# RMS-norm statistics: the last tile's squares are summed on the vector engine instead of by extra PE matmuls

A Trainium2 kernel in raw Bass, reviewed for correctness before it was run.

## The reference

~~~python
import jax, jax.numpy as jnp
from jax import lax
import numpy as np
D_MODEL = 1024
BATCH = 1
SEQ = 512
DEPTH = 2
N_A_LAYERS = DEPTH // 2
N_B_LAYERS = DEPTH - N_A_LAYERS
EPS = 1e-5
N_MOD = 9
D_FF = 2816
FFN_HALF = 0.5
SSM_EXPAND = 2
D_INNER = SSM_EXPAND * D_MODEL
SSM_HEADDIM = 64
SSM_HEADS = D_INNER // SSM_HEADDIM
SSM_GROUPS = 8
SSM_STATE = 128
CONV_WIDTH = 4
CHUNK = 128
CONV_DIM = D_INNER + 2 * SSM_GROUPS * SSM_STATE
IN_PROJ_DIM = D_INNER + CONV_DIM + SSM_HEADS
ATT_HEADS = 16
KV_HEADS = 4
HEAD_DIM = 64
WINDOW = 128
kernel_name = "yoco_mamba2_swa_sink_macaron_adaln"
def rmsnorm(x, w):
    xf = x.astype(jnp.float32)
    y = xf * lax.rsqrt(jnp.mean(xf * xf, axis=-1, keepdims=True) + EPS)
    return (y * w.astype(jnp.float32)).astype(x.dtype)
def modulate(h, shift, scale):
    return h * (1 + scale[:, None, :]) + shift[:, None, :]
def swiglu(h, w_gu, w_down):
    g, u = jnp.split(h @ w_gu, 2, axis=-1)
    return (jax.nn.silu(g) * u) @ w_down
def causal_dwconv(u, w, b):
    y = lax.conv_general_dilated(u, w[:, None, :], window_strides=(1,),
                                 padding=[(CONV_WIDTH - 1, 0)],
                                 dimension_numbers=("NWC", "WIO", "NWC"),
                                 feature_group_count=u.shape[-1])
    return y + b
def ssd_scan(x, dt, A, Bm, Cm):
    b, l, h, p = x.shape
    g, n = Bm.shape[-2:]
    r = h // g
    nc = l // CHUNK
    X = (x * dt[..., None]).reshape(b, nc, CHUNK, g, r, p)
    a = jnp.moveaxis((dt * A).reshape(b, nc, CHUNK, g, r), 2, -1)
    a_cs = jnp.cumsum(a, axis=-1)
    Bc = Bm.reshape(b, nc, CHUNK, g, n)
    Cc = Cm.reshape(b, nc, CHUNK, g, n)
    idx = jnp.arange(CHUNK)
    causal = idx[:, None] >= idx[None, :]
    seg = a_cs[..., :, None] - a_cs[..., None, :]
    Lmat = jnp.exp(jnp.where(causal, seg, -jnp.inf))
    CB = jnp.einsum("bclgn,bcsgn->bcgls", Cc, Bc)
    y_diag = jnp.einsum("bcgrls,bcsgrp->bclgrp", CB[:, :, :, None] * Lmat, X)
    decay_to_end = jnp.exp(a_cs[..., -1:] - a_cs)
    chunk_states = jnp.einsum("bclgn,bcgrl,bclgrp->bcgrpn", Bc, decay_to_end, X)
    chunk_decay = jnp.exp(a_cs[..., -1])
    def step(state, inp):
        s_c, d_c = inp
        return state * d_c[..., None, None] + s_c, state
    init = jnp.zeros((b, g, r, p, n), jnp.float32)
    _, prev = lax.scan(step, init, (jnp.moveaxis(chunk_states, 1, 0),
                                    jnp.moveaxis(chunk_decay, 1, 0)))
    prev = jnp.moveaxis(prev, 0, 1)
    y_off = jnp.einsum("bclgn,bcgrpn,bcgrl->bclgrp", Cc, prev, jnp.exp(a_cs))
    return (y_diag + y_off).reshape(b, l, h, p)
def mamba2_mixer(h, w_in, conv_w, conv_b, dt_bias, a_log, d_skip, norm_w, w_out):
    b, l, _ = h.shape
    f32 = jnp.float32
    z, xbc, dt = jnp.split(h @ w_in, [D_INNER, D_INNER + CONV_DIM], axis=-1)
    xbc = jax.nn.silu(causal_dwconv(xbc, conv_w, conv_b))
    xs, Bm, Cm = jnp.split(xbc, [D_INNER, D_INNER + SSM_GROUPS * SSM_STATE], axis=-1)
    dt = jax.nn.softplus(dt.astype(f32) + dt_bias.astype(f32))
    A = -jnp.exp(a_log.astype(f32))
    xs_h = xs.astype(f32).reshape(b, l, SSM_HEADS, SSM_HEADDIM)
    y = ssd_scan(xs_h, dt, A,
                 Bm.astype(f32).reshape(b, l, SSM_GROUPS, SSM_STATE),
                 Cm.astype(f32).reshape(b, l, SSM_GROUPS, SSM_STATE))
    y = y + d_skip.astype(f32)[:, None] * xs_h
    y = y.reshape(b, l, D_INNER) * jax.nn.silu(z.astype(f32))
    yg = y.reshape(b, l, SSM_GROUPS, D_INNER // SSM_GROUPS)
    yg = yg * lax.rsqrt(jnp.mean(yg * yg, axis=-1, keepdims=True) + EPS)
    y = yg.reshape(b, l, D_INNER) * norm_w.astype(f32)
    return y.astype(h.dtype) @ w_out
def to_bands(t):
    b, l = t.shape[:2]
    nb = l // WINDOW
    blocks = t.reshape(b, nb, WINDOW, *t.shape[2:])
    prev = jnp.pad(blocks[:, :-1], ((0, 0), (1, 0)) + ((0, 0),) * (blocks.ndim - 2))
    return jnp.concatenate([prev, blocks], axis=2)
def shared_kv(x, norm_w, shift, scale, w_kv, b_kv):
    b, l, _ = x.shape
    h = modulate(rmsnorm(x, norm_w), shift, scale)
    k, v = jnp.split(h @ w_kv + b_kv, 2, axis=-1)
    k = k.reshape(b, l, KV_HEADS, HEAD_DIM)
    v = v.reshape(b, l, KV_HEADS, HEAD_DIM)
    return to_bands(k), to_bands(v)
def swa_sink_attention(h, k_band, v_band, w_q, b_q, sinks, w_o, b_o):
    b, l, _ = h.shape
    nb = l // WINDOW
    r = ATT_HEADS // KV_HEADS
    f32 = jnp.float32
    q = (h @ w_q + b_q).reshape(b, nb, WINDOW, KV_HEADS, r, HEAD_DIM)
    s = jnp.einsum("bnqkrd,bnskd->bkrnqs", q.astype(f32), k_band.astype(f32)) * HEAD_DIM ** -0.5
    qpos = jnp.arange(WINDOW)[:, None] + WINDOW
    kpos = jnp.arange(2 * WINDOW)[None, :]
    local = (kpos <= qpos) & (kpos > qpos - WINDOW)
    mask = local[None] & ((jnp.arange(nb)[:, None, None] > 0) | (kpos[None] >= WINDOW))
    logits = jnp.where(mask, s, -jnp.inf)
    sink = sinks.astype(f32).reshape(1, KV_HEADS, r, 1, 1)
    m = jnp.maximum(jnp.max(logits, axis=-1), sink)
    p = jnp.exp(logits - m[..., None])
    denom = jnp.sum(p, axis=-1) + jnp.exp(sink - m)
    probs = (p / denom[..., None]).astype(v_band.dtype)
    o = jnp.einsum("bkrnqs,bnskd->bnqkrd", probs, v_band)
    return o.reshape(b, l, ATT_HEADS * HEAD_DIM) @ w_o + b_o
def setup_inputs(seed: int = 0) -> dict:
    key = jax.random.key(seed)
    ks = jax.random.split(key, 32)
    f32 = jnp.float32
    nrm = lambda k, shape, s: jax.random.normal(k, shape, f32) * s
    D = D_MODEL
    dt0 = jnp.exp(jax.random.uniform(ks[10], (N_A_LAYERS, SSM_HEADS), f32,
                                     np.log(1e-3), np.log(1e-1)))
    dt_bias = dt0 + jnp.log(-jnp.expm1(-dt0))
    return {
        "x": nrm(ks[0], (BATCH, SEQ, D), 1.0),
        "c": nrm(ks[1], (BATCH, D), 1.0),
        "ffn_norm_w": 1.0 + nrm(ks[2], (DEPTH, 2, D), 0.02),
        "ffn_w_gu": nrm(ks[3], (DEPTH, 2, D, 2 * D_FF), D ** -0.5),
        "ffn_w_down": nrm(ks[4], (DEPTH, 2, D_FF, D), D_FF ** -0.5),
        "mod_w": nrm(ks[5], (DEPTH, D, N_MOD * D), 0.5 * D ** -0.5),
        "mod_b": nrm(ks[6], (DEPTH, N_MOD * D), 0.02),
        "mix_norm_w": 1.0 + nrm(ks[7], (DEPTH, D), 0.02),
        "ssm_w_in": nrm(ks[8], (N_A_LAYERS, D, IN_PROJ_DIM), D ** -0.5),
        "ssm_conv_w": nrm(ks[9], (N_A_LAYERS, CONV_WIDTH, CONV_DIM), CONV_WIDTH ** -0.5),
        "ssm_conv_b": nrm(ks[11], (N_A_LAYERS, CONV_DIM), 0.02),
        "ssm_dt_bias": dt_bias,
        "ssm_a_log": jnp.log(jax.random.uniform(ks[12], (N_A_LAYERS, SSM_HEADS), f32, 1.0, 16.0)),
        "ssm_d": 1.0 + nrm(ks[13], (N_A_LAYERS, SSM_HEADS), 0.1),
        "ssm_norm_w": 1.0 + nrm(ks[14], (N_A_LAYERS, D_INNER), 0.02),
        "ssm_w_out": nrm(ks[15], (N_A_LAYERS, D_INNER, D), D_INNER ** -0.5),
        "kv_norm_w": 1.0 + nrm(ks[16], (D,), 0.02),
        "kv_mod_w": nrm(ks[17], (D, 2 * D), 0.5 * D ** -0.5),
        "kv_mod_b": nrm(ks[18], (2 * D,), 0.02),
        "w_kv": nrm(ks[19], (D, 2 * KV_HEADS * HEAD_DIM), D ** -0.5),
        "b_kv": nrm(ks[20], (2 * KV_HEADS * HEAD_DIM,), 0.02),
        "attn_w_q": nrm(ks[21], (N_B_LAYERS, D, ATT_HEADS * HEAD_DIM), D ** -0.5),
        "attn_b_q": nrm(ks[22], (N_B_LAYERS, ATT_HEADS * HEAD_DIM), 0.02),
        "attn_sinks": nrm(ks[23], (N_B_LAYERS, ATT_HEADS), 0.5),
        "attn_w_o": nrm(ks[24], (N_B_LAYERS, ATT_HEADS * HEAD_DIM, D), (ATT_HEADS * HEAD_DIM) ** -0.5),
        "attn_b_o": nrm(ks[25], (N_B_LAYERS, D), 0.02),
        "final_norm_w": 1.0 + nrm(ks[26], (D,), 0.02),
    }
def reference(x, c, ffn_norm_w, ffn_w_gu, ffn_w_down, mod_w, mod_b, mix_norm_w,
              ssm_w_in, ssm_conv_w, ssm_conv_b, ssm_dt_bias, ssm_a_log, ssm_d,
              ssm_norm_w, ssm_w_out, kv_norm_w, kv_mod_w, kv_mod_b, w_kv, b_kv,
              attn_w_q, attn_b_q, attn_sinks, attn_w_o, attn_b_o, final_norm_w):
    c_act = jax.nn.silu(c)
    k_band = v_band = None
    for i in range(DEPTH):
        if i == N_A_LAYERS:
            kv_shift, kv_scale = jnp.split(c_act @ kv_mod_w + kv_mod_b, 2, axis=-1)
            k_band, v_band = shared_kv(x, kv_norm_w, kv_shift, kv_scale, w_kv, b_kv)
        mod = c_act @ mod_w[i] + mod_b[i]
        sh1, sc1, g1, shm, scm, gm, sh2, sc2, g2 = jnp.split(mod, N_MOD, axis=-1)
        h = modulate(rmsnorm(x, ffn_norm_w[i, 0]), sh1, sc1)
        x = x + FFN_HALF * g1[:, None, :] * swiglu(h, ffn_w_gu[i, 0], ffn_w_down[i, 0])
        h = modulate(rmsnorm(x, mix_norm_w[i]), shm, scm)
        if i < N_A_LAYERS:
            j = i
            y = mamba2_mixer(h, ssm_w_in[j], ssm_conv_w[j], ssm_conv_b[j], ssm_dt_bias[j],
                             ssm_a_log[j], ssm_d[j], ssm_norm_w[j], ssm_w_out[j])
        else:
            j = i - N_A_LAYERS
            y = swa_sink_attention(h, k_band, v_band, attn_w_q[j], attn_b_q[j],
                                   attn_sinks[j], attn_w_o[j], attn_b_o[j])
        x = x + gm[:, None, :] * y
        h = modulate(rmsnorm(x, ffn_norm_w[i, 1]), sh2, sc2)
        x = x + FFN_HALF * g2[:, None, :] * swiglu(h, ffn_w_gu[i, 1], ffn_w_down[i, 1])
    return rmsnorm(x, final_norm_w)
_drawn_inputs = setup_inputs
def setup_inputs(seed=0):
    import zlib
    import numpy as np
    out = dict(_drawn_inputs(seed))
    spreads = {}
    factors = {'ffn_norm_w': 8.0,
     'mix_norm_w': 6.58,
     'ssm_conv_b': 21.217,
     'ssm_d': 200.0,
     'ssm_norm_w': 26.613,
     'kv_norm_w': 21.356,
     'kv_mod_b': 8.0,
     'b_kv': 64.0,
     'attn_b_q': 8.0,
     'attn_sinks': 200.0,
     'attn_b_o': 64.0,
     'final_norm_w': 23.397}
    for name, (base, spread) in spreads.items():
        noise = np.random.default_rng([zlib.crc32(name.encode()), seed]).standard_normal(out[name].shape)
        drawn = base * np.exp(spread * noise) if base else spread * noise
        out[name] = __import__('jax').numpy.asarray(drawn.astype(out[name].dtype))
    for name, factor in factors.items():
        out[name] = (out[name] * factor).astype(out[name].dtype)
    return out
~~~

## The kernel before

This version passed the check below.

Parts that the change does not touch are left out, as marked.

~~~python
from contextlib import ExitStack
import concourse.bass as bass
from concourse import mybir
F32 = mybir.dt.float32
F32R = mybir.dt.float32r
ALU = mybir.AluOpType
ACT = mybir.ActivationFunctionType
AX = mybir.AxisListType
P = 128
D = 1024
T = 512
DT = D // P
FF = 2816
FT = FF // P
DIN = 2048
HEADS, GROUPS, HPG, HDIM = 32, 8, 4, 64
NCH = T // P
KV, QH = 4, 16
EPS = 1e-5
MASKED = -3.0e38
RING = 4
ONE = 1
SLAB = 8 * P
GU_SLABS = 2 * FT
DOWN_SPJ = 3
FFN_SLABS = GU_SLABS + DOWN_SPJ * DT
IN_SLABS = 6 * GROUPS
OUT_SLABS = 2 * DT
KV_SLABS = 4
Q_SLABS = DT
O_SLABS = DT
S_FFN0 = 0
S_IN = S_FFN0 + FFN_SLABS
S_OUT = S_IN + IN_SLABS
S_FFN1 = S_OUT + OUT_SLABS
S_KV = S_FFN1 + FFN_SLABS
S_FFN2 = S_KV + KV_SLABS
S_Q = S_FFN2 + FFN_SLABS
S_O = S_Q + Q_SLABS
S_FFN3 = S_O + O_SLABS
SLABS = S_FFN3 + FFN_SLABS
(M_SH1A, M_SC1A, M_G1A, M_SHMA, M_SCMA, M_GMA, M_SH2A, M_SC2A, M_G2A, M_KVSH, M_KVSC,
 M_SH1B, M_SC1B, M_G1B, M_SHMB, M_SCMB, M_GMB, M_SH2B, M_SC2B, M_G2B) = range(20)
NMOD = 20
MOD_FIRST = 2
MOD_GU = GU_SLABS // 8
MOD_DOWN = 4
MOD_FFN = MOD_GU + MOD_DOWN
COLS = {}
# ... lines 50 to 55 left out
NCOLS = _at
SSM_CONV = GROUPS * 4 * 5
NSSM = SSM_CONV + 16 + 16
NROWS_S = 2 * HEADS
NROWS_A = KV * HDIM + QH
FIRST_LINE = 1248
def trunk(nc, w_stream, w_mod, w_first, w_dt, x_in, c_in, c_32_in, cols_in, ssm_cols_in, ssm_rows_in, att_rows_in, out):
    ctx = ExitStack()
    with ctx:
        def sem(name):
            return ctx.enter_context(nc.semaphore(name))
        def sb(stack, name, shape, dt=F32):
            return stack.enter_context(nc.sbuf_tensor(name, shape, dt))
# ... lines 69 to 149 left out
        bank = [ctx.enter_context(nc.psum_tensor(f"bank{i}", [P, T], F32)) for i in range(8)]
# ... lines 151 to 181 left out
            s = l % RING
            dve.wait_ge(w_hi, 4 * b4 + l + 1)
            nc.vector.tensor_tensor(w_lo_sb[:, s, 0:width], raw[:, s, 0:width], w_hi_sb[:, s, 0:width],
                                    ALU.subtract).then_inc(w_lo, 1)
        def product3(ps, s_hi, s_lo, m_hi, m_lo, start, stop):
            nc.tensor.matmul(ps, s_hi, m_hi, start=start, stop=False)
            nc.tensor.matmul(ps, s_hi, m_lo, start=False, stop=False)
            return nc.tensor.matmul(ps, s_lo, m_hi, start=False, stop=stop)
        def use_slab(pe, b4, l, ps, m_hi, m_lo, k0=0, tiles=8, ktiles=8, ready=None):
            s = l % RING
            pe.wait_ge(w_lo, 4 * b4 + l + 1)
            for k in range(tiles):
                if ready is not None:
                    ready(k0 + k)
                w = slice(k * P, (k + 1) * P)
                mm = product3(ps, w_hi_sb[:, s, w], w_lo_sb[:, s, w], m_hi[:, k0 + k, :], m_lo[:, k0 + k, :],
                              k0 + k == 0, k0 + k == ktiles - 1)
            mm.then_inc(slab_used, 1)
        half = (slice(0, T // 2), slice(T // 2, T))
        h_before = (0, 8, 24, 40, 56, 64, 80)
        PAIR = 5
        def x_before(st):
            return 9 * (st - 1) + (st > PAIR)
        def ss_before(st):
            return 9 * (st - 1) - 2 * (st > PAIR)
        def last_half(st, hf):
            return 8 + hf * (2 if st == PAIR else 1)
        def rs_before(st):
            return 4 * st - 2 if st else 0
        def use_pair_half(pe, b4, l, banks, m_hi, m_lo, hf, ready=None, stat=None):
            for k in range(8):
                if k == 6 and stat is not None:
                    stat_tensor(pe, stat, 1)
                if ready is not None:
                    ready(8 * hf + k)
                w = slice(k * P, (k + 1) * P)
                for q in range(2):
                    s = l + q
                    if k == 0:
                        pe.wait_ge(w_lo, 4 * b4 + s + 1)
                    mm = product3(banks[q][:, half[hf]], w_hi_sb[:, s, w], w_lo_sb[:, s, w],
                                  m_hi[:, k, half[hf]], m_lo[:, k, half[hf]], k == 0, k == 7)
                    if k == 7 and hf == 1:
                        mm.then_inc(slab_used, 1)
        def use_pair(pe, b4, l, banks, m_hi, m_lo, ready=None):
            for k in range(8):
# ... lines 228 to 230 left out
                for q in range(2):
# ... lines 232 to 236 left out
                    if k == 7:
                        mm.then_inc(slab_used, 1)
        def mod_block(dve, v, j, first=False):
            if first:
                dve.wait_ge(first_loaded[8 * v + j], 16)
# ... lines 242 to 245 left out
            to = mod[:, bass.ds(v, 1), j:j + 1].rearrange("p v j -> p (v j)")
            nc.vector.scalar_tensor_tensor(w, w, 1.0, c_row[:, :], ALU.mult, ALU.mult, accum_out=to).then_inc(mod_step, 1)
        def mod_collect(dve, v):
            dve.wait_ge(mod_step, 8 * v + 8)
            b = cols[:, COLS["modb"][0]:COLS["modb"][1]].rearrange("p (v j) -> p v j", j=DT)
            nc.vector.tensor_tensor(mod[:, v, :], mod[:, v, :], b[:, v, :], ALU.add).then_inc(mod_col, 1)
        def load_mod(sp, m, slot, first=False):
            if not first:
                sp.wait_ge(mod_step, m - 1)
            sp.dma_start(mod_raw[:, slot, :], w_mod[m]).then_inc(mod_loaded[slot], 16)
        def square(act, st, j):
            act.wait_ge(x_ready, x_before(st) + j + 1)
            nc.scalar.activation(tmp[:, 0, :], x[:, j, :], ACT.Square).then_inc(sq_ready, 1)
        def square_half(act, st, hf):
            act.wait_ge(x_ready, x_before(st) + last_half(st, hf))
            nc.scalar.activation(tmp[:, 0, half[hf]], x[:, DT - 1, half[hf]], ACT.Square).then_inc(sq_ready, 1)
        def pair_square_half(act, hf):
            act.wait_ge(x_ready, x_before(PAIR) + 7 + 2 * hf)
            nc.scalar.activation(c_row[:, half[hf]], x[:, DT - 2, half[hf]], ACT.Square).then_inc(sq_ready, 1)
        def clear_sum(dve):
            nc.vector.memset(sumsq[:, :], 0.0)
            nc.vector.memset(tmp[:, 0, :], 0.0).then_inc(ss_step, 1)
        def add_square(dve, st, j):
            dve.wait_ge(sq_ready, ONE + x_before(st) + j)
            dve.wait_ge(ss_step, ss_before(st) + j + 1)
            nc.vector.tensor_tensor(sumsq[:, :], sumsq[:, :], tmp[:, 0, :], ALU.add).then_inc(ss_step, 1)
        def stat_tensor(pe, st, hf):
            pe.wait_ge(ss_step, ss_before(st + 1))
            if hf == 1:
                pe.wait_ge(rs_step, rs_before(st) + 1)
            nc.tensor.matmul(bank[6][:, half[hf]], ones[:, :], sumsq[:, half[hf]], start=True, stop=False)
            pe.wait_ge(sq_ready, ONE + x_before(st) + last_half(st, hf))
            if st == PAIR:
                nc.tensor.matmul(bank[6][:, half[hf]], ones[:, :], c_row[:, half[hf]], start=False, stop=False)
            nc.tensor.matmul(bank[6][:, half[hf]], ones[:, :], tmp[:, 0, half[hf]], start=False,
                             stop=True).then_inc(stat_done, 1)
        def rstd_scalar(act, st, hf=None):
            at = slice(0, T) if hf is None else half[hf]
            done = 2 * (hf or 0) + rs_before(st)
            act.wait_ge(stat_done, done // 2 + 1)
            nc.scalar.activation(rstd[:, at], bank[6][:, at], ACT.Ln, bias=eps[:, 0:1], scale=1.0 / D).then_inc(rs_step, 1)
            act.wait_ge(rs_step, done + 1)
            nc.scalar.activation(rstd[:, at], rstd[:, at], ACT.Exp, scale=-0.5).then_inc(rs_step, 1)
        def columns_vector(dve, count, sc, w):
            nc.vector.scalar_tensor_tensor(scale_col[:, :], mod[:, sc, :], 1.0, w, ALU.add, ALU.mult).then_inc(col_step, 1)
            dve.wait_ge(col_step, count)
        def norm_tile(j, hf):
            if hf is None:
                return tmp[:, j % 2, :]
            return (tmp[:, 0, half[0]], tmp[:, 1, half[0]], tmp[:, 1, half[1]])[j % 3]
        def norm_vector(dve, st, hs, sh, hi, lo, hf=None, between=None):
            at = slice(0, T) if hf is None else half[hf]
            h0 = h_before[hs] + 8 * (hf or 0)
            depth = 2 if hf is None else 3
            def rest(j):
                dve.wait_ge(h_hi_ready, h0 + j + 1)
                nc.vector.scalar_tensor_tensor(lo[:, j, at], norm_tile(j, hf), mod[:, sh, j:j + 1], hi[:, j, at],
                                               ALU.add, ALU.subtract).then_inc(h_lo_ready, 1)
            dve.wait_ge(rs_step, rs_before(st) + (4 if hf == 1 or hf is None and st else 2))
            for j in range(DT):
# ... lines 306 to 323 left out
        def first_norm_vector(dve):
# ... lines 325 to 362 left out
            def rest(j):
                dve.wait_ge(h_hi_ready, j + 1)
                nc.vector.scalar_tensor_tensor(h_lo[:, j, :], norm_tile(j, None), mod[:, M_SH1A, j:j + 1], h_hi[:, j, :],
                                               ALU.add, ALU.subtract).then_inc(h_lo_ready, 1)
            for v in (M_SC1A, M_SH1A):
                sum_of(v, 0)
# ... lines 369 to 371 left out
            for b in range(DT // 2):
# ... lines 373 to 384 left out
                if b == 1:
                    prep_lo(dve, 0, 2)
                    prep_lo(dve, 0, 3)
        def turn_over_scalar(act, st, hs, sh, hi, n1, late=False):
            def between(j):
                if j == 0 and late:
# ... lines 391 to 395 left out
                if j == 4:
                    square_half(act, st, 1)
                if j == DT - 1:
                    if not late:
                        prep_hi(act, n1 // 4, 2)
                    prep_hi(act, n1 // 4, 3)
                    log_tables()
            rstd_scalar(act, st, 0)
            norm_scalar(act, hs, sh, hi, 0, between)
            rstd_scalar(act, st, 1)
            norm_scalar(act, hs, sh, hi, 1)
        def turn_over_vector(dve, st, hs, sh, hi, lo, n1, gate, late=False):
            def between(j):
                if j == 2 and late:
                    prep_lo(dve, n1 // 4, 1)
                if j == 2 and st == PAIR:
                    dve.wait_ge(slab_used, RING + n1 - 1)
                    pair_update_half(dve, 1)
                if j == 4:
                    dve.wait_ge(slab_used, RING + n1)
                    update_half(dve, bank[7], gate, 1)
            norm_vector(dve, st, hs, sh, hi, lo, 0, between)
            prep_lo(dve, n1 // 4, 2)
            prep_lo(dve, n1 // 4, 3)
            norm_vector(dve, st, hs, sh, hi, lo, 1)
        def pair_update_half(dve, hf):
            j = DT - 2
            nc.vector.scalar_tensor_tensor(x[:, j, half[hf]], bank[4][:, half[hf]], mod[:, M_GMB, j:j + 1],
                                           x[:, j, half[hf]], ALU.mult, ALU.add).then_inc(x_ready, 1)
        def update_half(dve, ps, gate, hf):
            nc.vector.scalar_tensor_tensor(x[:, DT - 1, half[hf]], ps[:, half[hf]], gate, x[:, DT - 1, half[hf]],
                                           ALU.mult, ALU.add).then_inc(x_ready, 1)
        def widths(l, spj):
            return 6 * P if spj == DOWN_SPJ and l % spj == spj - 1 else SLAB
        def last_tile_tensor(pe, n, spj, ps, m_hi, m_lo, ktiles, st, stat_after):
            for hf in range(2):
                for s in range(spj):
                    r = (n + s) % RING
                    if hf == 0:
                        pe.wait_ge(w_lo, n + s + 1)
                    for k in range(8 * s, min(8 * s + 8, ktiles)):
                        w = slice((k - 8 * s) * P, (k - 8 * s + 1) * P)
                        mm = product3(ps[hf][:, half[hf]], w_hi_sb[:, r, w], w_lo_sb[:, r, w],
# ... lines 439 to 445 left out
        def project_tensor(pe, n0, ktiles, spj, m_hi, m_lo, ready, st, stat_after):
            for j in range(DT - 1):
                if spj == 1 and j > 1:
                    pe.wait_ge(x_ready, x_before(st) + j - 1)
                for s in range(spj):
                    use_slab(pe, n0 // 4, j * spj + s, bank[4 + j % 2][:, :], m_hi, m_lo, 8 * s,
                             min(8, ktiles - 8 * s), ktiles, ready if j == 0 else None)
            if spj == 1:
                pe.wait_ge(x_ready, x_before(st) + DT - 2)
            last_tile_tensor(pe, n0 + spj * (DT - 1), spj, (bank[5], bank[7]), m_hi, m_lo, ktiles, st, stat_after)
        def log_tables():
            nc.scalar.preload_act_table_set("natural_log")
        def silu_tables():
            nc.scalar.preload_act_table_set("silu_and_others")
        def project_scalar(act, n0, spj, st, last=False):
            log_tables()
            for j in range(DT):
# ... lines 463 to 472 left out
        def project_vector(dve, n0, spj, gate, st, last=False, mod0=None):
            clear_sum(dve)
            for j in range(DT):
                v = None if mod0 is None else mod0 + j // 2
                at = 5 * (j % 2)
                for s in range(spj):
                    if v is not None:
                        mod_block(dve, v, at + s)
                    l = j * spj + s + 2
                    if last and l >= DT * spj:
                        continue
                    if j < DT - 1 or l < spj * j + RING:
                        prep_lo(dve, n0 // 4, l, widths(l, spj))
                if v is not None:
                    for k in range(at + spj, 8 if j % 2 else 5):
                        mod_block(dve, v, k)
                    if j % 2 == 1:
                        mod_collect(dve, v)
                add_square(dve, st, j)
                if j < DT - 1:
                    dve.wait_ge(slab_used, RING + n0 + (j + 1) * spj)
                    nc.vector.scalar_tensor_tensor(x[:, j, :], bank[4 + j % 2][:, :], gate(j), x[:, j, :],
                                                   ALU.mult, ALU.add).then_inc(x_ready, 1)
                else:
                    dve.wait_ge(half_done, st)
                    update_half(dve, bank[5], gate(j), 0)
            if mod0 is not None:
                dve.wait_ge(mod_col, mod0 + MOD_DOWN)
        def ffn_turns(eng, mod0, turn, halved):
            turns = FT // 2
            if mod0 is None:
                if halved:
                    turn(0, None, 0, True)
                with eng.Fori(int(halved), turns) as i:
                    turn(i, None, 0)
            elif halved:
                turn(0, None, 0, True)
                with eng.Fori(0, MOD_GU) as v:
                    for part in range(2):
                        turn(2 * v + (part + 1), mod0 + v, part)
            else:
                with eng.Fori(0, MOD_GU) as v:
                    for part in range(2):
                        turn(2 * v + part, mod0 + v, part)
                turn(turns - 1, None, 0)
        def down_mod(mod0):
            return None if mod0 is None else mod0 + MOD_GU
        def keep_warm(pe, count, b=7):
            for _ in range(count):
                nc.tensor.matmul(bank[b][:, 0:P], ones[:, :], ones[:, :], start=True, stop=True)
        def first_quad(pe):
# ... lines 524 to 569 left out
            for k in range(4, 8):
                pair_step(1, k)
        def ffn_tensor(pe, k, n0, hs, st, mod0=None, halved=False):
            def turn(i, v, part, first=False):
                b4 = n0 // 4 + i
                ready = lambda j: pe.wait_ge(h_lo_ready, h_before[hs] + j + 1)
                if first and k == 0:
                    first_quad(pe)
                    pe.wait_ge(a_ready, ONE + 1)
                    return
                if first:
                    for hf in range(2):
                        for u in range(2):
                            use_pair_half(pe, b4, 2 * u, bank[2 * u:2 * u + 2], h_hi, h_lo, hf,
                                          ready if u == 0 else None, st - 1 if hf == u == 0 else None)
                    pe.wait_ge(a_ready, ONE + FT * k + 1)
                    return
                for u in range(2):
                    use_pair(pe, b4, 2 * u, bank[2 * u:2 * u + 2], h_hi, h_lo, ready if u == 0 and not halved else None)
            ffn_turns(pe, mod0, turn, halved)
            project_tensor(pe, n0 + GU_SLABS, FT, DOWN_SPJ, a_hi, a_lo,
                           lambda f: pe.wait_ge(a_lo_ready, ONE + FT * k + f + 1), st, 3)
        def ffn_scalar(act, k, n0, st, mod0=None, halved=False, last=False, between=None):
            def turn(i, v, part, first=False):
                b4 = n0 // 4 + i
                def preps(u):
                    prep_hi(act, b4, 2 * u + 2)
                    prep_hi(act, b4, 2 * u + 3)
                def leave(u):
                    f = 2 * i + u
                    act.wait_ge(slab_used, RING + 4 * b4 + 2 * u + 1)
                    act.wait_ge(a_ready, ONE + FT * k + f)
                    nc.scalar.activation(tmp[:, 0, :], bank[2 * u][:, :], ACT.Silu).then_inc(silu_done, 1)
                    act.wait_ge(a_ready, ONE + FT * k + f + 1)
                    nc.scalar.activation(a_hi[:, f, :], tmp[:, 1, :],
                                         ACT.Copy).then_inc(a_hi_ready, 1)
# ... lines 606 to 618 left out
            project_scalar(act, n0 + GU_SLABS, DOWN_SPJ, st, last)
        def ffn_vector(dve, k, n0, g, st, mod0, cols_before, halved=False, last=False, between=None):
            def turn(i, v, part, first=False):
                b4 = n0 // 4 + i
                def blocks(u):
# ... lines 624 to 631 left out
                def leave(u):
                    f = 2 * i + u
                    dve.wait_ge(silu_done, FT * k + f + 1)
                    dve.wait_ge(slab_used, RING + 4 * b4 + 2 * u + 2)
                    dve.wait_ge(a_lo_ready, ONE + FT * k + f)
                    nc.vector.tensor_tensor(tmp[:, 1, :], tmp[:, 0, :], bank[2 * u + 1][:, :],
                                            ALU.mult).then_inc(a_ready, 1)
# ... lines 639 to 682 left out
        sums_rows = nc.dram_tensor("sums_rows", (NCH, GROUPS, HPG * P), F32, kind="Internal").ap()
        decay_rows = nc.dram_tensor("decay_rows", (GROUPS, NCH * HPG * P), F32, kind="Internal").ap()
# ... lines 685 to 687 left out
        def scan_a_tensor(pe, g, pp, c):
# ... lines 689 to 692 left out
            if c < NCH - 1:
                nc.tensor.transpose(bank[4][:, 2 * P:3 * P], bc[:, pp, 0, chunk[c]], ident[:, :])
            nc.tensor.matmul(cb, bc[:, pp, 0, chunk[c]], bc[:, pp, 1, chunk[c]], start=True, stop=True).then_inc(turned, 1)
        def scan_b_tensor(pe, g, pp, c):
            pe.wait_ge(mixed, 4 * g + c + 1)
# ... lines 698 to 837 left out
        SOFT_A = 17
# ... lines 839 to 1017 left out
        def ssm_vector(dve):
# ... lines 1019 to 1026 left out
            nc.vector.tensor_copy(from_mid[HDIM:, :], upto[HDIM:, :])
            nc.vector.tensor_scalar(from_mid[0:HDIM, :], upto[0:HDIM, :], -1.0, None, ALU.add).then_inc(from_mid_ready, 1)
            prep_lo(dve, n4, 4)
            v, na, e, sv, s2 = (soft[:, q, :] for q in range(5))
# ... lines 1031 to 1093 left out
            def group(g):
# ... lines 1095 to 1097 left out
                def carry(c):
                    new = bank[6][:, 0:HPG * HDIM]
                    flat = state[:, :, :].rearrange("p q n -> p (q n)")
                    if c:
# ... lines 1102 to 1107 left out
                        dve.wait_ge(st_done, 3 * g + c + 1)
                        nc.vector.tensor_tensor(flat, flat, new, ALU.add).then_inc(state_ready, 1)
                    else:
                        dve.wait_ge(st_done, 3 * g + 1)
                        nc.vector.tensor_copy(flat, new).then_inc(state_ready, 1)
                    dve.wait_ge(state_ready, 3 * g + c + 1)
                def gather(c):
# ... lines 1115 to 1117 left out
                    dve.wait_ge(y_done, 4 * g + c + 1)
                    nc.vector.tensor_tensor(t, t, y_bank(c), ALU.add).then_inc(y_step, 1)
                def next_conv(t):
                    conv_vector(dve, g + 1, 1 - pp, t, bank[t % 2])
                def gated():
                    dve.wait_ge(silu_z, 2 * g + 2)
                    dve.wait_ge(y_step, 4 * g + 4)
                    nc.vector.tensor_tensor(tmp[:, :, :], tmp[:, :, :], zs[:, :, :], ALU.mult).then_inc(gate_ready, 1)
                def add_squares():
                    dve.wait_ge(gsq_ready, g + 1)
                    nc.vector.tensor_tensor(zs[:, 0, :], zs[:, 0, :], zs[:, 1, :], ALU.add).then_inc(gsum_ready, 1)
                if g < 2:
                    mix_parts(g, 0)
# ... lines 1131 to 1180 left out
                if 0 < g < last_group:
                    mix_decays(g + 1, 0)
                for t in range(2):
                    dve.wait_ge(y_hi_ready, 2 * g + t + 1)
                    nc.vector.tensor_tensor(y_lo[:, 2 * g + t, :], tmp[:, t, :], y_hi[:, 2 * g + t, :],
                                            ALU.subtract).then_inc(y_lo_ready, 1)
            for g in range(GROUPS):
                group(g)
            dve.wait_ge(y_lo_ready, ONE + 16)
            clear_sum(dve)
            for j in range(DT):
                for l in ((6 + j,) if j < 4 else (2 * j + 2, 2 * j + 3)):
                    prep_lo(dve, S_OUT // 4, l)
                add_square(dve, 2, j)
                if j < DT - 1:
                    dve.wait_ge(slab_used, RING + S_OUT + (5 + j if j < 4 else 2 * j + 2))
                    nc.vector.scalar_tensor_tensor(x[:, j, :], out_bank(j), mod[:, M_GMA, j:j + 1], x[:, j, :],
                                                   ALU.mult, ALU.add).then_inc(x_ready, 1)
                else:
                    dve.wait_ge(half_done, 2)
                    update_half(dve, bank[1], mod[:, M_GMA, j:j + 1], 0)
        k_ready, v_ready = sem("k_ready"), sem("v_ready")
        def kv_tensor(pe):
            n4 = S_KV // 4
            ready = lambda j: pe.wait_ge(h_lo_ready, h_before[3] + j + 1)
            for hf in range(2):
                use_pair_half(pe, n4, 0, bank[0:2], hkv_hi, hkv_lo, hf, ready, 3 if hf == 0 else None)
                if hf == 0:
                    pe.wait_ge(w_lo, 4 * n4 + 4)
                for c in range(2 * hf, 2 * hf + 2):
                    o = slice((c - 2 * hf) * 2 * P, (c - 2 * hf + 1) * 2 * P)
                    for k in range(DT):
                        w = slice(k * P, (k + 1) * P)
                        mm = product3(bank[2 + hf][:, o], hkv_hi[:, k, chunk[c]], hkv_lo[:, k, chunk[c]],
                                      w_hi_sb[:, 2:4, w], w_lo_sb[:, 2:4, w], k == 0, k == DT - 1)
            mm.then_inc(slab_used, 2)
        def kv_scalar(act):
            n4 = S_KV // 4
            def between(j):
                if j in (2, 3):
                    prep_hi(act, n4, j + 2)
                if j == 4:
                    for l in range(2):
# ... lines 1224 to 1228 left out
        def kv_vector(dve):
# ... lines 1230 to 1234 left out
            for l in range(2):
                nc.vector.tensor_tensor(v_all[:, 2 * l:2 * l + 2, :], bank[2 + l][:, :].rearrange("p (c d) -> p c d", c=2),
                                        att_rows[:, 0:KV * HDIM].unsqueeze(1).broadcast_to([P, 2, KV * HDIM]),
                                        ALU.add).then_inc(v_ready, 1)
        att_consts, bq_ready, q_ready, gb_step = sem("att_consts"), sem("bq_ready"), sem("q_ready"), sem("gb_step")
        scored, masked, max_step = sem("scored"), sem("masked"), sem("max_step")
# ... lines 1241 to 1244 left out
        UNITS = 2 * DT
        EARLY = 6
# ... lines 1247 to 1250 left out
        def att_tensor(pe):
            n4 = S_Q // 4
            ready = lambda j: pe.wait_ge(h_lo_ready, h_before[5] + j + 1)
            def scores(u):
# ... lines 1255 to 1257 left out
                if hf == 0:
                    pe.wait_ge(q_ready, ONE + t + 1)
                if u:
                    pe.wait_ge(masked, ONE + 2 * u)
                for b in range(2):
                    blk = 2 * hf + b
# ... lines 1264 to 1282 left out
            def values(u):
# ... lines 1284 to 1287 left out
                if hf == 0 and t < 2:
                    pe.wait_ge(q_ready, ONE + 3 + t)
                if hf == 0 and t > 1:
                    pe.wait_ge(o_lo_ready, ONE + t - 1)
                for b in range(2):
                    blk = 2 * hf + b
# ... lines 1294 to 1303 left out
            def query_steps(t, k0, k1):
                if k0 == 0:
                    pe.wait_ge(w_lo, 4 * n4 + t + 1)
                    pe.wait_ge(q_ready, ONE + (t - 3 if t < 6 else t - 1))
                for k in range(k0, k1):
                    w = slice(k * P, (k + 1) * P)
# ... lines 1310 to 1313 left out
            def output_step(l, j, k, ps, start, stop):
                w = slice((j % 2 * 4 + k % 4) * P, (j % 2 * 4 + k % 4 + 1) * P)
                pe.wait_ge(o_lo_ready, ONE + k + 1)
                return product3(ps[:, :], w_hi_sb[:, l % RING, w], w_lo_sb[:, l % RING, w],
                                o_hi[:, k, :], o_lo[:, k, :], start, stop)
            def step(i):
# ... lines 1320 to 1323 left out
                if k == 0:
                    pe.wait_ge(w_lo, S_O + j // 2 + 1)
                    if j < 2:
                        pe.wait_ge(q_ready, ONE + 7 + j)
                    else:
                        pe.wait_ge(early_added, j - 1)
# ... lines 1330 to 1341 left out
            LATE = (4, 5, 0, 1, 2, 3)
# ... lines 1343 to 1354 left out
            for u in range(UNITS):
                if u == UNITS - 2:
                    pe.wait_ge(masked, ONE + 2 * UNITS)
                    late_steps(0, 4, 6)
                turn(u)
# ... lines 1360 to 1370 left out
            for hf in range(2):
                for j in (DT - 2, DT - 1):
                    if hf == 0:
                        pe.wait_ge(w_lo, S_O + j + 1)
                        pe.wait_ge(x_ready, x_before(PAIR) + j - 5)
                    elif j == DT - 2:
                        pe.wait_ge(x_ready, x_before(PAIR) + 7)
                    ps = bank[(4, (5, 7)[hf])[j - (DT - 2)]][:, half[hf]]
                    for k in range(8):
# ... lines 1380 to 1386 left out
        def att_scalar(act):
# ... lines 1388 to 1406 left out
            def output_hi(t):
                act.wait_ge(o_done, ONE + 2 * t + 2)
                nc.scalar.activation(o_hi[:, t, :], bank[2 + t % 2][:, :], ACT.Copy).then_inc(o_hi_ready, 1)
            act.wait_ge(bq_ready, 1)
# ... lines 1411 to 1434 left out
            for j in range(EARLY):
                act.wait_ge(x_ready, x_before(PAIR) + j + 1)
                nc.scalar.activation(tmp[:, j % 2, :], x[:, j, :], ACT.Square).then_inc(sq_ready, 1)
                if j == 2:
                    prep_hi(act, n4, 15)
# ... lines 1440 to 1443 left out
        PREP_AT = {0: 6, 2: 7, 3: 8, 4: 9, 6: 10, 8: 11, 11: 12, 14: 13}
        def att_vector(dve):
# ... lines 1446 to 1451 left out
            def mask_and_max(u):
# ... lines 1453 to 1457 left out
                for ab in range(2):
                    dve.wait_ge(scored, ONE + 2 * u + ab + 1)
                    nc.vector.tensor_tensor(probs[:, u % 4, 2 * ab:2 * ab + 2, :].rearrange("p b k -> p (b k)")[:, lo:],
                                            bank[4 + ab][:, lo:], mask[:, :, :].rearrange("p b k -> p (b k)")[:, lo:],
                                            ALU.add).then_inc(masked, 1)
                dve.wait_ge(masked, ONE + 2 * u + 2)
                nc.vector.tensor_reduce(st[:, 0, :], probs[:, u % 4, :, :], AX.X, ALU.max, negate=True).then_inc(max_step, 1)
                dve.wait_ge(max_step, 3 * u + 1)
# ... lines 1466 to 1468 left out
                dve.wait_ge(max_step, 3 * u + 2)
                nc.vector.tensor_tensor(four(2), by_tile(sinks), four(1), ALU.add).then_inc(max_step, 1)
            def normalise(u):
                st = stat4[:, u % 4, :, :]
                dve.wait_ge(exp_ready, 4 * u + 4)
                dve.wait_ge(sink_exp, u + 1)
                nc.vector.tensor_tensor(st[:, 4, :], st[:, 3, :], st[:, 2, :], ALU.add).then_inc(den_step, 1)
                dve.wait_ge(den_step, 2 * u + 1)
                nc.vector.reciprocal(st[:, 5, :], st[:, 4, :]).then_inc(den_step, 1)
# ... lines 1478 to 1486 left out
            def add_early(j):
# ... lines 1488 to 1493 left out
                nc.vector.scalar_tensor_tensor(x[:, j, :], bank[j % 2][:, :], mod[:, M_GMB, j:j + 1], x[:, j, :],
                                               ALU.mult, ALU.add).then_inc(early_added, 1)
            prep_lo(dve, n4, 4)
            dve.wait_ge(att_consts, 6)
# ... lines 1498 to 1514 left out
            prep_lo(dve, n4, 14)
            nc.vector.memset(sumsq[:, :], 0.0).then_inc(ss_step, 1)
            dve.wait_ge(early_added, EARLY)
            def add_late_square(j):
                dve.wait_ge(sq_ready, ONE + x_before(PAIR) + j + 1)
                dve.wait_ge(ss_step, ss_before(PAIR) + j + 1)
                nc.vector.tensor_tensor(sumsq[:, :], sumsq[:, :], tmp[:, j % 2, :], ALU.add).then_inc(ss_step, 1)
            for j in range(EARLY):
                if j % 2:
                    dve.wait_ge(slab_used, RING + S_O + EARLY // 2 + j // 2 + 1)
                else:
                    dve.wait_ge(late_done, j // 2 + 1)
                late = bank[4 + j] if j < 2 else bank[j - 2]
                nc.vector.scalar_tensor_tensor(x[:, j, :], late[:, :], mod[:, M_GMB, j:j + 1], x[:, j, :],
                                               ALU.mult, ALU.add).then_inc(x_ready, 1)
                if j:
                    add_late_square(j - 1)
                if j == 2:
                    prep_lo(dve, n4, 15)
            dve.wait_ge(late_done, EARLY // 2 + 1)
            pair_update_half(dve, 0)
            add_late_square(EARLY - 1)
            dve.wait_ge(half_done, PAIR)
            update_half(dve, bank[5], mod[:, M_GMB, DT - 1:DT], 0)
            prep_lo(dve, n4, 16)
            prep_lo(dve, n4, 17)
        mods0 = MOD_FIRST
        mods1 = MOD_FIRST + MOD_FFN
        @block.sync
        def _(sp):
            def load_first(m):
                sp.dma_start(first_mod[:, m, :], w_mod[m]).then_inc(first_loaded[m], 16)
            sp.dma_start(c_32[:, :, :].rearrange("p k m -> p (k m)"), c_32_in).then_inc(c_32_loaded, 16)
            for part, loaded in enumerate((x_loaded, x_rest_loaded)):
                sp.dma_start(x[:, 4 * part:4 * part + 4, :].rearrange("p j t -> p (j t)"),
                             x_in[:, 4 * T * part:4 * T * (part + 1)]).then_inc(loaded, 16)
            def first_slab(n):
                sp.dma_start(raw[:, n, :], w_stream[n]).then_inc(raw_loaded[n], 16)
            def first_shifts(b):
                sp.dma_start(first_mod[:, 2 * b:2 * b + 2, :].rearrange("p j d -> p (j d)"),
                             w_first[b - 1]).then_inc(first_loaded[2 * b], 16)
            sp.dma_start(c_row[:, :], c_in.partition_broadcast(P)).then_inc(c_loaded, 16)
            load_first(DT)
            load_first(DT + 1)
            sp.dma_start(cols[:, :], cols_in).then_inc(in_loaded, 16)
            load_first(0)
# ... lines 1561 to 1633 left out
            for j in range(4, DT + 1, 4):
                sp.wait_ge(out_ready, j)
                sp.dma_start(out[:, j - 4:j, half[0]], x[:, j - 4:j, half[0]]).then_inc(out_stored, 16)
            for j in range(2, DT + 1, 2):
                sp.wait_ge(out_ready, DT + j)
                sp.dma_start(out[:, j - 2:j, half[1]], x[:, j - 2:j, half[1]]).then_inc(out_stored, 16)
            sp.wait_ge(out_stored, 16 * 6)
        @block.gpsimd
        def _(pool):
            nc.gpsimd.memset(ones[:, :], 1.0).then_inc(slab_used, RING)
            nc.gpsimd.memset(eps[:, :], EPS).then_inc(consts, 1)
            for n, starts_at_one in enumerate((sq_ready, a_ready, a_lo_ready, y_lo_ready, gstat_done, q_ready, scored, masked,
# ... lines 1646 to 1678 left out
        def _(act):
# ... lines 1680 to 1684 left out
            act.wait_ge(c_loaded, 16)
            nc.scalar.activation(c_row[:, :], c_row[:, :], ACT.Silu).then_inc(c_ready, 1)
            log_tables()
            act.wait_ge(consts, 1)
# ... lines 1689 to 1721 left out
        def _(dve):
# ... lines 1723 to 1743 left out
            for hf in range(2):
                dve.wait_ge(rs_step, rs_before(6) + 2 * hf + 2)
                for j in range(DT):
                    nc.vector.scalar_tensor_tensor(x[:, j, half[hf]], x[:, j, half[hf]], cols[:, w + j:w + j + 1],
                                                   rstd[:, half[hf]], ALU.mult, ALU.mult).then_inc(out_ready, 1)
                    if hf == 0 and j == 3:
                        dve.wait_ge(slab_used, RING + SLABS)
                        update_half(dve, bank[7], gate, 1)
        @block.tensor
        def _(pe):
            pe.wait_ge(slab_used, RING)
            keep_warm(pe, 20)
            for j in range(DT):
                pe.wait_ge(first_sq_ready, j + 1)
                mm = nc.tensor.matmul(bank[6][:, :], ones[:, :], first_sq[:, j, :], start=(j == 0), stop=(j == DT - 1))
            mm.then_inc(stat_done, 1)
            pe.wait_ge(rs_step, 2)
            keep_warm(pe, 16)
# ... lines 1762 to 1826 left out
def kernel(**inputs):
# ... lines 1828 to 1832 left out
    args = [nc.dram_tensor(n, a.shape, mybir.dt.from_np(a.dtype), kind="ExternalInput").ap() for n, a in arrays.items()]
    out = nc.dram_tensor("trunk_out", (P, DT, T), F32, kind="ExternalOutput").ap()
# ... lines 1835 to 1839 left out
~~~

## The change

The sum of squares behind each RMS norm used to be finished on the tensor engine, with extra accumulating fp32 matmuls for the last tile's square (and for the pair tile after attention). The change adds those squares into `sumsq` on the vector engine, half by half, in the new `add_last_half`, so that each half's statistic becomes one matmul by `ones`. The `ss_step` count becomes uniform at 11 per stage before the last, and `stat_tensor` waits for the half it needs. The final norm's second half keeps the two-matmul form, since no turn-over follows it.

~~~diff
--- before.py
+++ after.py
@@ -199,12 +199,13 @@
             mm.then_inc(slab_used, 1)
         half = (slice(0, T // 2), slice(T // 2, T))
         h_before = (0, 8, 24, 40, 56, 64, 80)
         PAIR = 5
+        LAST = 6
         def x_before(st):
             return 9 * (st - 1) + (st > PAIR)
         def ss_before(st):
-            return 9 * (st - 1) - 2 * (st > PAIR)
+            return 11 * (st - 1)
         def last_half(st, hf):
             return 8 + hf * (2 if st == PAIR else 1)
         def rs_before(st):
             return 4 * st - 2 if st else 0
@@ -268,17 +269,31 @@
         def add_square(dve, st, j):
             dve.wait_ge(sq_ready, ONE + x_before(st) + j)
             dve.wait_ge(ss_step, ss_before(st) + j + 1)
             nc.vector.tensor_tensor(sumsq[:, :], sumsq[:, :], tmp[:, 0, :], ALU.add).then_inc(ss_step, 1)
+        def add_last_half(dve, st, hf):
+            steps = 9 + hf if st != PAIR else 8 + 2 * hf
+            at = half[hf]
+            def add(square):
+                dve.wait_ge(ss_step, ss_before(st) + steps)
+                nc.vector.tensor_tensor(sumsq[:, at], sumsq[:, at], square, ALU.add).then_inc(ss_step, 1)
+            if st == PAIR:
+                dve.wait_ge(sq_ready, ONE + x_before(st) + 7 + 2 * hf)
+                add(c_row[:, at])
+                steps += 1
+            dve.wait_ge(sq_ready, ONE + x_before(st) + last_half(st, hf))
+            add(tmp[:, 0, at])
         def stat_tensor(pe, st, hf):
-            pe.wait_ge(ss_step, ss_before(st + 1))
             if hf == 1:
                 pe.wait_ge(rs_step, rs_before(st) + 1)
-            nc.tensor.matmul(bank[6][:, half[hf]], ones[:, :], sumsq[:, half[hf]], start=True, stop=False)
-            pe.wait_ge(sq_ready, ONE + x_before(st) + last_half(st, hf))
-            if st == PAIR:
-                nc.tensor.matmul(bank[6][:, half[hf]], ones[:, :], c_row[:, half[hf]], start=False, stop=False)
-            nc.tensor.matmul(bank[6][:, half[hf]], ones[:, :], tmp[:, 0, half[hf]], start=False,
+            if st == LAST and hf == 1:
+                nc.tensor.matmul(bank[6][:, half[1]], ones[:, :], sumsq[:, half[1]], start=True, stop=False)
+                pe.wait_ge(sq_ready, ONE + x_before(st) + last_half(st, 1))
+                nc.tensor.matmul(bank[6][:, half[1]], ones[:, :], tmp[:, 0, half[1]], start=False,
+                                 stop=True).then_inc(stat_done, 1)
+                return
+            pe.wait_ge(ss_step, ss_before(st + 1) - (0 if hf else (2 if st == PAIR else 1)))
+            nc.tensor.matmul(bank[6][:, half[hf]], ones[:, :], sumsq[:, half[hf]], start=True,
                              stop=True).then_inc(stat_done, 1)
         def rstd_scalar(act, st, hf=None):
             at = slice(0, T) if hf is None else half[hf]
             done = 2 * (hf or 0) + rs_before(st)
@@ -413,8 +428,10 @@
                     pair_update_half(dve, 1)
                 if j == 4:
                     dve.wait_ge(slab_used, RING + n1)
                     update_half(dve, bank[7], gate, 1)
+                if j == 5:
+                    add_last_half(dve, st, 1)
             norm_vector(dve, st, hs, sh, hi, lo, 0, between)
             prep_lo(dve, n1 // 4, 2)
             prep_lo(dve, n1 // 4, 3)
             norm_vector(dve, st, hs, sh, hi, lo, 1)
@@ -495,8 +512,9 @@
                                                    ALU.mult, ALU.add).then_inc(x_ready, 1)
                 else:
                     dve.wait_ge(half_done, st)
                     update_half(dve, bank[5], gate(j), 0)
+                    add_last_half(dve, st, 0)
             if mod0 is not None:
                 dve.wait_ge(mod_col, mod0 + MOD_DOWN)
         def ffn_turns(eng, mod0, turn, halved):
             turns = FT // 2
@@ -1198,8 +1216,9 @@
                                                    ALU.mult, ALU.add).then_inc(x_ready, 1)
                 else:
                     dve.wait_ge(half_done, 2)
                     update_half(dve, bank[1], mod[:, M_GMA, j:j + 1], 0)
+                    add_last_half(dve, 2, 0)
         k_ready, v_ready = sem("k_ready"), sem("v_ready")
         def kv_tensor(pe):
             n4 = S_KV // 4
             ready = lambda j: pe.wait_ge(h_lo_ready, h_before[3] + j + 1)
@@ -1535,8 +1554,9 @@
             pair_update_half(dve, 0)
             add_late_square(EARLY - 1)
             dve.wait_ge(half_done, PAIR)
             update_half(dve, bank[5], mod[:, M_GMB, DT - 1:DT], 0)
+            add_last_half(dve, PAIR, 0)
             prep_lo(dve, n4, 16)
             prep_lo(dve, n4, 17)
         mods0 = MOD_FIRST
         mods1 = MOD_FIRST + MOD_FFN
~~~

## The check

The check is the build for the chip, then a run in the instruction-level simulator with its race detector on. The run must end, and the outputs must be finite and agree with the reference within bounds. The ways it can end:

A. it passes
B. a data race: two accesses to the same memory (SBUF, PSUM or DRAM) that nothing orders, a PSUM bank conflict among them
C. a semaphore race: a wait that different increments can meet, or an increment or clear that is not ordered with a wait and can change what the wait sees
D. deadlock or hang: instructions wait on each other for ever, whether the build finds the cycle, the simulator stops, or the run times out
E. NaN or inf turns up in an output or on the way
F. wrong values: finite, but they differ from the reference by more than the check allows
G. a read of memory that was never written or still holds another tile's data, or an access out of bounds
H. the build refuses the kernel: no space, an operand or instruction that the hardware rules do not allow, or a check of the builder such as low-precision accumulation
I. the chip stops the program with an error

## The review, before the run

The riskiest part is the `ss_step` arithmetic: `ss_before` is now `11 * (st - 1)`, and every stage before the last must make exactly 11 increments, with each wait reachable at its place.

**Ordinary stages (1 to 4).** `clear_sum` gives 1 and `add_square` gives 8, making 9. `add_last_half(st, 0)` has `steps = 9`, waits for base + 9 and makes 10. In `turn_over_vector`, `add_last_half(st, 1)` waits for base + 10 and makes 11. PE waits for 11·st − 1 and then 11·st. These match. The `turn_over_vector` call sites lie in omitted lines, but the second half of x's last tile needs exactly one per stage.

**Stage 6 (LAST).** The base is 55. The nine steps reach 64 and the half-0 add reaches 65. PE's half-0 wait is 66 − 1 = 65. The half-1 branch drops the `ss_step` wait, but PE has already passed 65, so `sumsq[:, half[1]]` is complete. It still waits on `sq_ready` for `tmp`.

**Stage 5 (PAIR).** The base is 44. `att_vector` does not call `clear_sum`. It runs `nc.vector.memset(sumsq[:, :], 0.0).then_inc(ss_step, 1)`, which reaches 45. `add_late_square` then runs for j = 0 to 4 inside the loop and once more with `EARLY - 1`. That is six adds, reaching 51. The old `ss_before` agrees: its −2 after PAIR means seven steps there.

Next comes `add_last_half(dve, PAIR, 0)`, with `steps = 9 + hf if st != PAIR else 8 + 2 * hf`, so `steps` is 8. Its first `add` executes `dve.wait_ge(ss_step, ss_before(st) + steps)`, a wait for 52.

The count is 51. Only the vector engine's own program increments `ss_step`, and the next increment is attached to the instruction behind this wait. The shown code from the memset to the end of `att_vector` has no gap that could hide another increment. The right base is 7 + 2·hf: waits of 51 and 52, then 53 and 54, with a total of 55. That total matches `ss_before(6)`, so the totals are right and only the starting offset is one too high.

The vector engine therefore stops for ever. PE's `stat_tensor(PAIR, 0)` waits for 55 − 2 = 53, `stat_done` never comes, and ScalarE stops in `rstd_scalar`.

**Could an earlier surplus satisfy 52?** Stages 1 to 4 add exactly 44. An initial value of one in `ss_step` would have loosened the old PE wait by one step, leaving the last `sumsq` add unordered with PE's read. The earlier version passed.

**Earlier failures looked for:**
- `tmp[:, 0, half[0]]`: the vector engine reads it before PE's stat matmul. `norm_vector` overwrites it only after `rs_step`, which follows `stat_done`. Safe.
- `tmp[:, 0, half[1]]`: `norm_tile` never uses this region. The read at j = 5 waits for `sq_ready`. Later Silu writes wait on PE's `slab_used`, and PE has by then waited on `ss_step`. Safe.
- `sumsq`: the half-1 add touches other columns than PE's half-0 read, and comes after the `rs_step` wait anyway. Safe.
- `bank[6]`: the half-1 matmul keeps `pe.wait_ge(rs_step, rs_before(st) + 1)`, so it starts after the Ln read of half 0. Safe.
- Turn-over cycle: the vector engine updates x at j = 4, ScalarE squares it at its own j = 4, and the vector engine adds it at j = 5. PE's half-1 stat comes at k = 6, before `ready(6)`. No cycle seen, though part of the norm loop is omitted.
- `sq_ready` at PAIR: `7 + 2 * hf` for `c_row` and 8 or 10 for `tmp` match the ten squares of that stage.
- Numerics: the same squares are added in fp32. Operands are 128 partitions of SBUF with equal widths. Nothing unwritten is read.

Least trust: the PAIR arm of `steps` in `add_last_half`.

A 2%, B 1.5%, C 1%, D 94%, E 0.3%, F 0.5%, G 0.3%, H 0.3%, I 0.1%.
Forecast: D.

## The result

The version deadlocked.

~~~text
DeadlockException: Deadlock detected!
simulate(): machine quiescent with 53 timeline(s) still parked — deadlock:
  core 0 I-12658: parked on DeviceAcquire { device: Engine { engine: PE, component: WAIT_STAGE }, role: OTHER, parts: DeviceParts { mask: 65535, mode: 0 } }
  core 0 I-12658: parked on SemWait { wait: SyncWait { sync_type: semaphore, id: 145, ant_name: Some("ss_step"), wait_mode: sem_ge_imm, wait_value: Some(53), wait_reg: None }, receive_overhead_ns: 29 }
  core 0 I-12659: parked on DeviceAcquire { device: Engine { engine: PE, component: WAIT_STAGE }, role: OTHER, parts: DeviceParts { mask: 65535, mode: 0 } }
  core 0 I-12660: parked on DeviceAcquire { device: Engine { engine: PE, component: WAIT_STAGE }, role: OTHER, parts: DeviceParts { mask: 65535, mode: 0 } }
  core 0 I-12661: parked on DeviceAcquire { device: Engine { engine: PE, component: WAIT_STAGE }, role: OTHER, parts: DeviceParts { mask: 65535, mode: 0 } }
  core 0 I-12662: parked on DeviceAcquire { device: Engine { engine: PE, component: WAIT_STAGE }, role: OTHER, parts: DeviceParts { mask: 65535, mode: 0 } }
  core 0 I-12663: parked on DeviceAcquire { device: Engine { engine: PE, component: WAIT_STAGE }, role: OTHER, parts: DeviceParts { mask: 65535, mode: 0 } }
  core 0 I-12664: parked on DeviceAcquire { device: Engine { engine: PE, component: WAIT_STAGE }, role: OTHER, parts: DeviceParts { mask: 65535, mode: 0 } }
  core 0 I-12665: parked on DeviceAcquire { device: Engine { engine: PE, component: WAIT_STAGE }, role: OTHER, parts: DeviceParts { mask: 65535, mode: 0 } }
  core 0 I-12674: parked on DeviceAcquire { device: Engine { engine: PE, component: ISSUE_QUEUE }, role: OTHER, parts: DeviceParts { mask: 65535, mode: 0 } }
  core 0 I-1267
~~~

## The repair

A later version passed the same check. Against the failing version:

~~~diff
--- before.py
+++ after.py
@@ -265,19 +265,19 @@
             nc.scalar.activation(c_row[:, half[hf]], x[:, DT - 2, half[hf]], ACT.Square).then_inc(sq_ready, 1)
         def clear_sum(dve):
             nc.vector.memset(sumsq[:, :], 0.0)
             nc.vector.memset(tmp[:, 0, :], 0.0).then_inc(ss_step, 1)
         def add_square(dve, st, j):
             dve.wait_ge(sq_ready, ONE + x_before(st) + j)
             dve.wait_ge(ss_step, ss_before(st) + j + 1)
             nc.vector.tensor_tensor(sumsq[:, :], sumsq[:, :], tmp[:, 0, :], ALU.add).then_inc(ss_step, 1)
         def add_last_half(dve, st, hf):
-            steps = 9 + hf if st != PAIR else 8 + 2 * hf
+            steps = 9 + hf if st != PAIR else 7 + 2 * hf
             at = half[hf]
             def add(square):
                 dve.wait_ge(ss_step, ss_before(st) + steps)
                 nc.vector.tensor_tensor(sumsq[:, at], sumsq[:, at], square, ALU.add).then_inc(ss_step, 1)
             if st == PAIR:
                 dve.wait_ge(sq_ready, ONE + x_before(st) + 7 + 2 * hf)
                 add(c_row[:, at])
                 steps += 1
             dve.wait_ge(sq_ready, ONE + x_before(st) + last_half(st, hf))
~~~

## Why

The fault is the PAIR arm of one line in `add_last_half`: `steps = 9 + hf if st != PAIR else 8 + 2 * hf`. The helper waits for `ss_before(st) + steps` before each add, so `steps` must equal the number of `ss_step` increments the stage has already made.

In an ordinary stage that number is 9 before the half-0 add: one from `clear_sum` and eight from `add_square`. In stage 5, the pair stage, the vector program makes fewer. `ss_before(5)` is 11 · 4 = 44. `att_vector` then runs, in this order:

1. `nc.vector.memset(sumsq[:, :], 0.0).then_inc(ss_step, 1)`, which gives 45.
2. Five calls `add_late_square(j - 1)` in the loop over `EARLY = 6`, which give 50.
3. `add_late_square(EARLY - 1)`, which gives 51.
4. `update_half(...)`, which does not touch `ss_step`.
5. `add_last_half(dve, PAIR, 0)`, which waits on `sq_ready` and then for `ss_step` to reach 44 + 8 = 52.

The increment to 52 belongs to the `tensor_tensor` directly behind that wait, on the same engine. All `ss_step` increments in the printed code are made by the vector program, so the wait holds back its own increment.

The tensor engine's waiter comes in `stat_tensor(pe, PAIR, 0)`. Its wait is `ss_before(6) - 2`, which is 55 − 2 = 53. Its increments are the two half-0 adds, 52 and 53, which stand behind the stuck vector wait. The vector engine waits on itself, and the tensor engine waits on the vector engine. The tool's message shows the second waiter exactly: PE parked on `ss_step` with `wait_value: Some(53)`. The entries for PE's `WAIT_STAGE` and `ISSUE_QUEUE` from I-12659 on are instructions queued behind it.

The repair changes only that line, to `7 + 2 * hf`. The waits of `add_last_half` in stage 5 become 51 and 52 for half 0, then 53 and 54 for half 1. The four adds bring the count to 52, 53, 54 and 55.

That is a cure, not a silenced check. Each wait asks for exactly the count that the preceding add leaves, so the ordering between successive adds to `sumsq` is still kept. The final count of 55 equals `ss_before(6)`, so `ss_before` and PE's wait of 53 were right and did not need to change. The other lines printed in the repair diff are unchanged context.

The change's ordinary arm `9 + hf`, the `LAST` branch and the other three call sites have nothing to do with the deadlock.

The printed message is cut off, so it does not show the vector engine parked on 52; that comes from the code. The list of semaphores that start at one is partly left out. A start of one on `ss_step` would have let the wait for 52 pass, so the deadlock, together with the passing repair, points to a start of zero.

## On a chip

Yes, it would hang on a chip too, because the vector engine would wait for a count that only its own later instruction can produce, and the run would end in a timeout. This rests on the code's semaphore arithmetic and on the Trainium skill's page "Debugging Trainium Hangs", which gives an unsatisfiable set of semaphore waits as a cause of hangs; it was not run on a chip.

## The review in hindsight

The review was right, and its forecast of D matches the result. The deciding step was to count stage 5 on its own code and not by analogy with the ordinary stages: memset to 45, six adds to 51, against "a wait for 52". It also named PE's wait of 53, which is the value in the tool's message, and the offset of 7 that the repair uses.

It closed the main escape, a semaphore that starts one ahead, by noting that the older PE wait would then have left an add unordered in a version that passed. It also checked that the total of 55 was right, which kept the suspicion on the starting offset and off `ss_before`.

The old `- 2 * (st > PAIR)` already said that the pair stage makes seven steps where the others make nine, and the review used it as a second witness. One side remark is worded too widely: `norm_tile` does return a region that covers `tmp[:, 0, half[1]]` when `hf` is None, and avoids it in the halved turn-over, which is the case the remark is about. The forecast does not rest on it.

## What to carry to other kernels

When a helper shared by several stages waits on an absolute semaphore count, count the increments of each stage from that stage's own code, the special one first. A right total does not prove the waits in between: here stage 5 was written to make 11 increments in all, but its first new wait asked for one more than had been made by then. A wait that only the same engine's next instruction can satisfy never ends. Correction terms in the old count formula can show which stage differs and by how much, as `- 2 * (st > PAIR)` did here.
